# A change to a kernel

A Trainium2 kernel in Tile. Each change is traced through the code before it is run; then its result is given, and at the end why.

## The inputs

From the reference program:

~~~python
D_MODEL = 1024
BATCH = 1
SEQ = 256
DEPTH = 2
N_MIXERS = 4
GROUP_WIDTH = D_MODEL // N_MIXERS
HEADS = 4
HEAD_DIM = GROUP_WIDTH // HEADS
CONV_WIDTH = 3
SGU_CHUNK = 128
GLA_KEY_DIM = HEAD_DIM // 2
GLA_GATE_RANK = 16
GLA_GATE_NORMALIZER = 16.0
LA_CHUNK = 16
D_FF = 2816
N_EXPERTS = 8
TOP_K = 2
D_FF_EXPERT = 3584
N_MOD = 6
N_DENSE_LAYERS = (DEPTH + 1) // 2
N_MOE_LAYERS = DEPTH // 2
EPS = 1e-6
PROJ_SIZES = (
    GROUP_WIDTH, GROUP_WIDTH, GROUP_WIDTH,
    GROUP_WIDTH, GROUP_WIDTH,
    HEADS * GLA_KEY_DIM, HEADS * GLA_KEY_DIM, GROUP_WIDTH,
    GLA_GATE_RANK, GROUP_WIDTH,
    GROUP_WIDTH, GROUP_WIDTH, GROUP_WIDTH, GROUP_WIDTH,
)
IN_PROJ_WIDTH = sum(PROJ_SIZES)
N_HEADS = 16
HEAD_DIM_2 = D_MODEL // N_HEADS
HD = N_HEADS * HEAD_DIM_2
ROT_DIM = HEAD_DIM_2 // 4
ROPE_THETA = 500000.0
Q_BLOCK = 128
N_KV_GROUPS = 2
HEADS_PER_GROUP = N_HEADS // N_KV_GROUPS
CMP_LEN = 32
CMP_STRIDE = 16
CMP_HIDDEN = 256
SLC_LEN = 64
SLC_TOPK = 16
WIN = 512
def setup_inputs(seed=0):
    out = dict(first_inputs(seed))
    for name, value in second_inputs(seed + 1).items():
        if name != "x":
            out[name + "_2"] = value
    return out
def setup_inputs(seed=0):
    import zlib
    import numpy as np
    out = dict(_drawn_inputs(seed))
    spreads = {}
    factors = {'norm_ffn_g': 3.015,
     'sgu_norm_g': 8.0,
     'sgu_b': 8.0,
     'gla_b_gate': 5.515,
     'gla_norm_g': 7.513,
     'hgrn_lower_bounds': 3.35,
     'hgrn_norm_g': 8.0,
     'a_norm_2': 4.768,
     'a_b_f_2': 2.891,
     'a_q_gain_2': 8.0,
     'a_k_gain_2': 7.142,
     'kv_norm_2': 8.0,
     'kc_pe_2': 22.148,
     'vc_pe_2': 63.003,
     'kc_gain_2': 8.0,
     'ks_gain_2': 8.0,
     'kw_gain_2': 8.0,
     'b_norm_2': 8.0,
     'b_b_gate_2': 46.884,
     'b_q_gain_2': 8.0,
     'f_norm_2': 2.698,
     'f_conv_b_2': 5.654}
    for name, (base, spread) in spreads.items():
        noise = np.random.default_rng([zlib.crc32(name.encode()), seed]).standard_normal(out[name].shape)
        drawn = base * np.exp(spread * noise) if base else spread * noise
        out[name] = jnp.asarray(drawn.astype(out[name].dtype))
    for name, factor in factors.items():
        out[name] = (out[name] * factor).astype(out[name].dtype)
    return out
~~~

## The kernel

This version passes the check below. Parts that the changes do not touch are left out, as marked.

~~~python
from contextlib import ExitStack, contextmanager
import numpy as np
import concourse.bass as bass
import concourse.tile as tile
from concourse import mybir
from concourse._compat import with_exitstack
FT = mybir.dt.float32
FR = mybir.dt.float32r
BF = mybir.dt.bfloat16
I32 = mybir.dt.int32
U32 = mybir.dt.uint32
AF = mybir.ActivationFunctionType
OP = mybir.AluOpType
AX = mybir.AxisListType
P = 128
T = 256
D = 1024
NE = 8
# ... lines 19 to 32 left out
        self.at, self.parts, self.n, self.early = {}, [], 0, 0
# ... lines 34 to 38 left out
        self.at[name] = (self.n, a.shape[1])
# ... lines 40 to 42 left out
        return np.ascontiguousarray(np.concatenate(self.parts, 1).astype(np.float32, copy=False))
# ... lines 44 to 129 left out
    rows = np.concatenate([np.arange(512), 512 + _PAIRS, 768 + _PAIRS])
# ... lines 131 to 163 left out
class Stream:
# ... lines 165 to 170 left out
        self.held = 0
        self.across, self.AHEAD, self.pinned = False, -1, 0
        self.lent, self.other, self.until = [], [], 0
    def lend(self, tiles):
        self.lent += tiles
        self.load(self.held + self.RAW)
    def add(self, ap, halves=True):
# ... lines 178 to 192 left out
    def split_to(self, n, pool=False):
        n = min(n, self.SPLIT - self.pinned) - sum(self.across <= self.units[h // 2][1] for h in range(self.used, self.cut))
        while n > 0 and self.cut < 2 * len(self.units):
            u, h = divmod(self.cut, 2)
            if self.units[u][1]:
# ... lines 198 to 201 left out
                hi = self.splitp.tile([P, 1024], FR, name="hi", tag="hi")
                lo = self.splitp.tile([P, 1024], FR, name="lo", tag="lo")
# ... lines 204 to 212 left out
        for _ in range(2):
# ... lines 214 to 222 left out
        before, self.AHEAD = self.AHEAD, -1
# ... lines 224 to 243 left out
class Core:
# ... lines 245 to 253 left out
        self.part = ExitStack()
        self.mine = self.part.enter_context(tc.tile_pool(name="first", bufs=1, side="right"))
        self.psum = pool("psum", bufs=8, space=bass.MemoryType.PSUM)
# ... lines 257 to 271 left out
        ps = self.ps("warm")
        for _ in range(n):
# ... lines 274 to 282 left out
    def ps(self, name="ps"):
        self.names += 1
        return self.psum.tile([P, 512], FT, name=f"{name}{self.names}", tag="ps")
    def w(self, shape, name, dtype=FT, bufs=1):
        self.names += 1
        n = 4 * int(np.prod(shape[1:]))
        tag = next(t for t in self.classes if t >= n)
        if self.own and tag == 4096:
            return self.own.pool.tile(shape, dtype, name=f"{name}_{self.names}", tag="own", bufs=5)
        return self.work.tile(shape, dtype, name=f"{name}_{self.names}", tag=f"c{tag}", bufs=self.classes[tag])
# ... lines 293 to 299 left out
    def aside(self, shape, name, dtype, tag):
        if self.own:
            return self.w(shape, name, dtype)
        self.names += 1
        return self.nrm.tile(shape, dtype, name=f"{name}{self.names}", tag=tag, bufs=2)
    def phase(self, name, side="left", **classes):
        self.shut()
        self.open = ExitStack()
        self.classes = {int(k[1:]): n for k, n in classes.items()}
        self.work = self.open.enter_context(self.tc.tile_pool(name=name, bufs=1, reuse_waits="tile", side=side))
    def col(self, cols, sb, name, shape=None):
# ... lines 311 to 313 left out
    def cc(self, name):
        return self.col(self.kc, self.consts, name)
# ... lines 316 to 322 left out
    def split_of(self, src, shape, tag, hi_eng="v", bufs=1):
        hi = self.w(shape, tag + "h", FR, bufs)
        lo = self.w(shape, tag + "l", FR, bufs)
        self.split_into(hi, lo, src, hi_eng)
        return hi, lo
    def split_into(self, hi, lo, src, hi_eng="v"):
        if hi_eng == "v":
            self.nc.vector.tensor_copy(hi, src)
        else:
            self.nc.scalar.copy(hi, src)
        self.nc.vector.tensor_tensor(lo, src, hi.bitcast(FT), op=OP.subtract)
# ... lines 334 to 350 left out
                self.nrm.tile([P, D], FT, name=f"xn{self.names}", tag="xn", bufs=2))
    def turn_rows(self, xn, c):
        ps = self.ps("tr").rearrange("p (k t) -> p k t", k=4)
        for k in range(4):
            self.nc.tensor.transpose(ps[:, k], xn[:, (4 * c + k) * P:(4 * c + k + 1) * P], self.cc("ident"))
        return ps
    def feat(self, tt, c, ps, gain, shift):
        nc, v = self.nc, self.nc.vector
        j = 4 * c
        hi, lo = (h[:, j:j + 4, tt * P:(tt + 1) * P] for h in self.hT)
# ... lines 361 to 370 left out
        late = c == 0 and shift is not None
# ... lines 372 to 381 left out
    def feats(self, gain, shift=None, early=False):
        def rows(tt, r, xn, n):
# ... lines 384 to 386 left out
            else:
                if tt and n:
                    self.nc.vector.tensor_scalar(xn[:, s], self.x[:, tt, s], r, None, op0=OP.mult)
                else:
                    self.nc.scalar.activation(xn[:, s], self.x[:, tt, s], AF.Copy, scale=r)
        return rows, lambda tt, c, ps: self.feat(tt, c, ps, gain, shift), early
    def summed(self, tt, row, n):
        st, xn = row
        s = slice(n * 512, (n + 1) * 512)
        self.nc.scalar.activation(xn[:, s], self.x[:, tt, s], AF.Square, accum_out=st[:, n:n + 1])
        if n == 0:
            self.nc.vector.tensor_scalar(st[:, 2:3], st[:, 0:1], 1.0 / D, EPS, op0=OP.mult, op1=OP.add)
    def scaled(self, tt, row, then):
        st, xn = row
        self.rms(st[:, 3:4], st[:, 1:2], 1.0 / D, st[:, 2:3])
        for n in range(2):
            then[0](tt, st[:, 3:4], xn, n)
    def normed(self, then):
        rows = [self.rows() for _ in range(2)]
        for tt in range(2):
            for n in range(2):
                self.summed(tt, rows[tt], n)
        for tt in range(2):
            self.scaled(tt, rows[tt], then)
        yield
        ps = [[self.turn_rows(xn, c) for c in range(2)] for _, xn in rows]
        yield
        for tt in range(2):
# ... lines 415 to 418 left out
    def close(self, acc, items, gate, then, gap=None):
        rows = [self.rows() for _ in range(2)] if then else None
        m = len(items) // 2
        rest = []
        for tt in range(2):
            for n in range(2):
                for i, (g, half, first, last) in enumerate(items):
# ... lines 426 to 429 left out
                if not then:
                    t, c = slice(tt * P, (tt + 1) * P), slice(n * 512, (n + 1) * 512)
# ... lines 432 to 459 left out
    def feat_mm(self, ps, half):
        hi, lo = self.hT
        wh, wl = (t.rearrange("p (k c) -> p k c", k=8) for t in half)
        for k in range(8):
            self.mm3(ps, (wh[:, k], wl[:, k]), (hi[:, k], lo[:, k]), k == 0, k == 7)
    def tok_half(self, tt):
        hi, lo = self.hT
# ... lines 467 to 470 left out
        s = slice(tt * P, (tt + 1) * P)
        for j in range(8):
            wh, wl = self.firsts[j // 4 * 2:][:2]
            self.mm3(self.first[tt][:, :256], (hi[:, j, s], lo[:, j, s]), (wh[:, j % 4], wl[:, j % 4]), j == 0, j == 7)
# ... lines 475 to 477 left out
        ps = self.ps("fu")
# ... lines 479 to 488 left out
    def tok_halves(self):
        hi, lo = self.hT
        ps = [self.ps("tu"), self.ps("tu")]
        for h in range(2):
# ... lines 493 to 495 left out
            for tt in range(2):
                for k in range(4):
                    j, s = 4 * h + k, slice(tt * P, (tt + 1) * P)
                    self.mm3(ps[tt][:, :256], (hi[:, j, s], lo[:, j, s]), (wh[:, k], wl[:, k]), j == 0, j == 7)
        return ps
    def narrow(self, ap, n, queue=None):
        raw = self.w([P, 8, n], "nw", FT, 1)
# ... lines 503 to 505 left out
    def narrow_mm(self, wt, n):
        hi, lo = self.hT
        ps = self.ps("nr")[:n, :T]
        for k in range(8):
            self.mm3(ps, (wt[0][:, k], wt[1][:, k]), (hi[:, k], lo[:, k]), k == 0, k == 7)
        return ps
    def down_half(self, acc, g, half, first, last, tt, n):
        s, c = slice(tt * P, (tt + 1) * P), slice(n * 512, (n + 1) * 512)
        self.mm3(acc[tt][n], (g[0][:, s], g[1][:, s]), (half[0][:, c], half[1][:, c]), first, last)
    def down(self, acc, g, half, first, last):
        for tt in range(2):
            for n in range(2):
                self.down_half(acc, g, half, first, last, tt, n)
    def setup(self):
        nc, a, keep = self.nc, self.a, self.keep
        self.kc, self.kv = constants(), vectors(SHAPES)
        self.x = keep.tile([P, 2, D], FT, name="x")
        self.consts = keep.tile([P, self.kc.n], FT, name="consts")
        self.vecs = keep.tile([P, self.kv.n], FT, name="vecs")
        self.tables(nc.scalar, True)
        nc.scalar.dma_start(self.x, a["x"].rearrange("(t p) d -> p t d", p=P))
        self.hT = (keep.tile([P, 8, T], FR, name="hTh"), keep.tile([P, 8, T], FR, name="hTl"))
# ... lines 528 to 532 left out
        self.eps = keep.tile([P, 1], FT, name="eps")
        self.cT = self.mine.tile([P, 8], FT, name="cT")
# ... lines 535 to 538 left out
        self.modc = self.mine.tile([P, 2, 48], FT, name="modc")
        self.gs = self.mine.tile([P, 2, 2, 8], FT, name="gs")
        nc.gpsimd.memset(self.eps, EPS)
    def tables(self, queue, early):
        for t, cols, n in ((self.vecs, self.kv, "vecs"), (self.consts, self.kc, "consts")):
            c = slice(cols.early) if early else slice(cols.early, cols.n)
            queue.dma_start(t[:, c], self.a[n][:, c])
    def setup_late(self):
        nc = self.nc
        names = ["aqgain", "akgain", "kcgain", "ksgain", "kwgain", "bqgain"] + [n + l for n in ("glag", "hgg") for l in "01"]
        self.gains = self.keep.tile([P, len(names)], FT, name="gains")
        for i, n in enumerate(names):
            nc.gpsimd.tensor_scalar(self.gains[:, i:i + 1], self.vv(n), -0.5, None, op0=OP.mult)
        self.gain = {n: self.gains[:, i:i + 1] for i, n in enumerate(names)}
        nc.gpsimd.tensor_copy(self.identb, self.cc("ident"))
        nc.gpsimd.tensor_copy(self.negb, self.cc("causneg"))
        nc.gpsimd.tensor_copy(self.placeb, self.cc("place"))
        nc.gpsimd.tensor_copy(self.oneb, self.cc("one"))
        nc.gpsimd.memset(self.zerob, 0.0)
    def ada(self, l, g):
        nc = self.nc
        ps = self.ps("ada")
# ... lines 561 to 572 left out
        nc.scalar.copy(row, ps)
        tr = self.ps("adt")
        for b in range(4):
            nc.tensor.transpose(tr[:, b * P:(b + 1) * P], row[:, b * P:(b + 1) * P], self.cc("ident"))
# ... lines 577 to 585 left out
        if g > 0:
# ... lines 587 to 589 left out
            for h in range(2):
                gp = self.ps("gate")
                nc.tensor.matmul(gp, self.cc("ident")[:, 32 * (j0 + h):32 * (j0 + h) + 1].to_broadcast([P, P]), row,
                                 start=True, stop=True)
                c = slice(h * 512, (h + 1) * 512)
# ... lines 595 to 608 left out
    def lower_bounds(self):
        nc = self.nc
        t = self.w([P, 3, 2], "lb")
        self.lb = self.mine.tile([P, 2, 2], FT, name="lbs")
# ... lines 613 to 625 left out
    def linear(self, q, scale, masks, k, la, v, gain, gated, out):
        nc, w = self.nc, self.w
        ve, m = nc.vector, nc.tensor.matmul
        nt = k.shape[1]
# ... lines 630 to 634 left out
        for i in range(nt):
            ve.tensor_tensor_scan(b[:, i], self.cc("reset"), la[:, i], 0.0, op0=OP.mult, op1=OP.add)
# ... lines 637 to 654 left out
        ps = self.ps("lt")
        for tt in range(2):
            for i in range(nt):
                o = (tt * nt + i) * P
                nc.tensor.transpose(ps[:, o:o + P], ku[:, i, tt * P:(tt + 1) * P], self.cc("ident"))
        nc.scalar.copy(kut.rearrange("p a f -> p (a f)"), ps[:, :2 * nt * P])
        ps = [self.ps("lsc") for _ in range(hg)]
        for tt in range(2):
            s = slice(tt * P, (tt + 1) * P)
            for i in range(nt):
                o = (tt * nt + i) * P
                for h in range(hg):
                    r = slice(h * kd, (h + 1) * kd)
                    m(ps[h][:, o:o + P], kk[r, i, s], qq[r, i, s], start=True, stop=True)
        sc = [t[:, i:i + 2 * nt] for t in [w([P, 4, P], "lsc") for _ in range(2)] for i in range(0, 4, 2 * nt)]
        for h in range(hg):
            ve.tensor_tensor(sc[h], ps[h][:, :2 * nt * P].rearrange("p (a i) -> p a i", i=P),
                             self.cc("chunk")[:, None, :].to_broadcast([P, 2 * nt, P]), op=OP.mult)
        vx = w([P, 2, 2, 256], "vx")
        for i in range(2):
            ve.tensor_scalar(vx[:, i], v, self.cc("parity")[:, i:i + 1], None, op0=OP.mult)
# ... lines 676 to 681 left out
        ve.tensor_tensor(dec.rearrange("p (a n) -> p a n", a=nt), b.rearrange("p a (n j) -> p a n j", j=16)[:, :, :, 15],
                         self.cc("reset")[:, None, :16].to_broadcast([P, nt, 16]), op=OP.mult)
        ps = [self.ps("lkv") for _ in range(4)]
        st = [w([P, 64, 16], "lst") for _ in range(nt)]
        for i in range(nt):
            for tt in range(2):
                o = (i * 2 + tt) * P
                for h in range(hg):
                    hh = i * hg + h
                    for r in range(4):
                        s = slice(32 * r, 32 * r + 32)
# ... lines 693 to 695 left out
        for i in range(nt):
            for r in range(4):
# ... lines 698 to 701 left out
                else:
                    nc.scalar.copy(o, s)
            self.names += 1
            d = self.mine.tile([P, 64, 16], FT, name=f"ldec{self.names}", tag="row", bufs=3)
            nc.scalar.copy(d, dec[:, None, i * 16:(i + 1) * 16].to_broadcast([P, 64, 16]))
            ve.tensor_tensor_scan(f2(st[i]), f2(d), f2(st[i]), 0.0, op0=OP.mult, op1=OP.add)
        yield
        po = self.ps("lo").rearrange("p (a t) -> p a t", a=2)
        m(f(po).rearrange("p (a b) -> p a b", a=4), self.zerob.to_broadcast([P, P]), self.identb[:, None, :].to_broadcast([P, 4, P]),
          start=True, stop=False)
        for tt in range(2):
            s = slice(tt * P, (tt + 1) * P)
# ... lines 714 to 718 left out
        for n in range(1, 16):
            s = slice(n * 16, (n + 1) * 16)
# ... lines 721 to 726 left out
        m(ms, self.cc("mean64"), f(sq), start=True, stop=True)
# ... lines 728 to 731 left out
        self.split_into(out[0], out[1], y)
        yield
    def mixers(self, l, fill):
        nc, v = self.nc, self.nc.vector
        yh = self.w([P, 8, T], "yh", FR)
        yl = self.w([P, 8, T], "yl", FR)
# ... lines 738 to 741 left out
        def tok(ps, tag):
            t = self.w([P, 2, 256], tag)
            for tt in range(2):
                nc.scalar.copy(t[:, tt], ps[tt][:, :256])
            return t
        def whole(ps, tag):
            t = self.w([P, 2, T], tag)
            nc.scalar.copy(t, ps)
            return t
        hi = tok(self.first, "hi_")
# ... lines 752 to 764 left out
        ps = unit()
# ... lines 766 to 775 left out
        g1 = self.linear(hq, 1.0, self.cc("halves"), kf, laf, hi, self.gain[f"hgg{l}"], sg, (yh[:, 6:8], yl[:, 6:8]))
        next(g1)
        ps = self.ps("la")
# ... lines 779 to 787 left out
        v.tensor_scalar(scq, self.cc("quarter"), 32 ** -0.5, None, op0=OP.mult)
# ... lines 789 to 791 left out
        ps = self.tok_unit()
# ... lines 793 to 795 left out
        for tt in range(2):
# ... lines 797 to 799 left out
        for tt in range(2):
# ... lines 801 to 806 left out
        ps = self.ps("sgm").rearrange("p (a t) -> p a t", a=2)
# ... lines 808 to 819 left out
        self.split_into(yh[:, 2:4], yl[:, 2:4], ys)
        ps = unit()
        v.tensor_tensor(z, ps, z, op=OP.mult)
# ... lines 823 to 830 left out
        ps = unit()
        v.tensor_tensor(cv, ps, cv, op=OP.mult)
        next(g2)
        self.split_into(yh[:, 0:2], yl[:, 0:2], cv)
        return yh, yl, g1, g2
    def mixer_weights(self, l, queue):
# ... lines 837 to 839 left out
        w = self.w([P, 4, P], "sguw", FT, 1)
        queue.dma_start(w, a["sgu_w"][l])
        g = self.w([P, 256], "sgug", FT, 1)
        queue.dma_start(g, a["sgu_g"][l:l + 1, :].partition_broadcast(P).rearrange("p a d -> p (a d)"))
        b = self.w([P, 2, P], "sgub", FT, 1)
# ... lines 845 to 847 left out
        nc.vector.tensor_tensor(w, w, self.cc("upto")[:, None, :].to_broadcast([P, 4, P]), op=OP.mult)
        yield next(wag), w, g, b
    def residual(self, acc, gate, tt, n, tmp, eng=None):
        v = self.nc.vector
        s = slice(n * 512, (n + 1) * 512)
# ... lines 853 to 857 left out
    def accs(self):
        return [[self.ps("acc") for _ in range(2)] for _ in range(2)]
    def project(self, y, gate, then, order=range(8), between=lambda: None, acc=None, gap=None, close=None):
        k0 = 8 - self.TAIL
        if acc is None:
            acc = self.accs()
            for i, k in enumerate(order[:k0]):
# ... lines 865 to 870 left out
    def gated_ffn(self, pair, fill, gate, then, hT=None, gap=None):
# ... lines 872 to 874 left out
        for j in range(n):
# ... lines 876 to 879 left out
            if j == n - 1:
                g.append(pair(j, a, b))
# ... lines 882 to 885 left out
            if j < n - 1:
                g.append(pair(j, a, b))
# ... lines 888 to 891 left out
        return self.close(acc, [(*t, False, i == 3) for i, t in enumerate(items)], gate, then, gap)
# ... lines 893 to 918 left out
    def routing(self, l, n):
        nc = self.nc
        gain, shift = self.gs[:, l, n], self.modc[:, l, 24 * n:24 * n + 8]
        rows = []
        for cols, name in ((gain, "gr"), (shift, "sr")):
            rows.append(self.w([P, D], name))
            self.spread(rows[-1], cols)
        bias, weight = self.w([P, 8], "rb"), self.w([P, 8, 8], "rw")
        ps = self.ps("rb")[:, :8]
        for k in range(8):
            nc.tensor.matmul(ps, shift[:, k:k + 1].to_broadcast([P, P]), self.router[:, k], start=k == 0, stop=k == 7)
        nc.scalar.copy(bias, ps)
        nc.gpsimd.tensor_tensor(weight, self.router, gain[:, :, None].to_broadcast([P, 8, 8]), op=OP.mult)
        return rows, weight, bias
    def close_routed(self, acc, items, gate, mod, _):
# ... lines 934 to 936 left out
        rows = [self.rows() for _ in range(2)]
        hs = [[t.rearrange("p a b -> p (a b)")[:, tt * D:(tt + 1) * D] for tt in range(2)] for t in self.hT]
        junk, lg = self.ps("sq"), self.ps("lg")
        logits, idx = self.w([P, 2, 8], "logit"), self.w([P, 2, 8], "idx", U32)
        self.routes = self.keep.tile([P, 64], FT, name="routes")
        self.top, self.rank = (self.routes[:, i:i + 16].rearrange("p (t e) -> p t e", t=2) for i in (0, 16))
        self.hot = self.routes[:, 32:].rearrange("p (t i e) -> p t i e", t=2, i=2)
        self.sel = self.keep.tile([P, 2, 8], BF, name="sel")
        def turn(tt, n):
            ps = self.turn_rows(self.x[:, tt], n)
            t = self.nrm.tile([P, 4, P], FT, name=f"xt{tt}{n}", tag="tf", bufs=2)
            nc.scalar.copy(t, ps)
            yield
            for k in range(4):
                m(lg[:, 8 * tt:8 * tt + 8], t[:, k], weight[:, 4 * n + k], start=n + k == 0, stop=n + k == 4)
            yield
# ... lines 953 to 956 left out
        def split(tt, n):
            s = slice(n * 512, (n + 1) * 512)
            self.split_into(hs[0][tt][:, s], hs[1][tt][:, s], rows[tt][1][:, s], "s")
        def scaled(tt):
            st, xn = rows[tt]
            self.rms(st[:, 3:4], st[:, 1:2], 1.0 / D, st[:, 2:3])
            for n in range(2):
                s = slice(n * 512, (n + 1) * 512)
                v.scalar_tensor_tensor(xn[:, s], xn[:, s], st[:, 3:4], shift[:, s], op0=OP.mult, op1=OP.add)
        turns = [turn(tt, n) for tt in range(2) for n in range(2)]
        for tt in range(2):
            st, xn = rows[tt]
            for n in range(2):
                s = slice(n * 512, (n + 1) * 512)
                for i, (g, half, first, last) in enumerate(items):
# ... lines 972 to 979 left out
                self.residual(acc, gate, tt, n, xn, v)
# ... lines 981 to 983 left out
                nc.gpsimd.tensor_tensor(xn[:, s], self.x[:, tt, s], gain[:, s], op=OP.mult)
# ... lines 985 to 989 left out
        self.late = [self.row(None) for _ in range(2)]
        for _ in turns[2]:
            pass
        self.warm(4)
        next(turns[3])
        self.warm(4)
        next(turns[3])
        self.warm(9)
        scaled(1)
        self.s.ahead(1, True)
        top(1)
# ... lines 1001 to 1009 stand in the diff
        m(ps[:, 8:16], self.placeb, self.sel[:, 1], start=False, stop=True)
# ... lines 1011 to 1017 stand in the diff
        nc, v = self.nc, self.nc.vector
        m = nc.tensor.matmul
        top, hot = self.top, self.hot.rearrange("p t i e -> p (t i) e")
        tw = self.w([P, 2, 4], "tw")
        v.tensor_tensor(tw[:, :, 0:2], top[:, :, 0:2], top[:, :, 0:1].to_broadcast([P, 2, 2]), op=OP.subtract)
        nc.scalar.activation(tw[:, :, 0:2], tw[:, :, 0:2], AF.Exp)
        v.tensor_tensor(tw[:, :, 2:3], tw[:, :, 0:1], tw[:, :, 1:2], op=OP.add)
        v.reciprocal(tw[:, :, 3:4], tw[:, :, 2:3])
        v.tensor_tensor(tw[:, :, 0:2], tw[:, :, 0:2], tw[:, :, 3:4].to_broadcast([P, 2, 2]), op=OP.mult)
        self.comb = self.w([P, 2, 8], "comb")
        for tt in range(2):
            v.tensor_scalar(self.comb[:, tt], hot[:, 2 * tt], tw[:, tt, 0:1], None, op0=OP.mult)
            v.scalar_tensor_tensor(self.comb[:, tt], hot[:, 2 * tt + 1], tw[:, tt, 1:2], self.comb[:, tt],
                                   op0=OP.mult, op1=OP.add)
        ps = self.ps("all")
        for tt in range(2):
            m(ps[:, 0:8], self.oneb.to_broadcast([P, P]), self.sel[:, tt], start=tt == 0, stop=tt == 1)
        most = self.w([P, 1], "most")
# ... lines 1036 to 1082 stand in the diff
            wh, wl = (t.rearrange("p (k c) -> p k c", k=2) for t in half())
            for k in range(2):
                j = 2 * q + k
                self.mm3(ps, (xg[0][:, j], xg[1][:, j]), (wh[:, k], wl[:, k]), j == 0, j == 7)
        return ps
    def chunk_gate(self, a, b):
        s = self.aside([P, 512], "es", FT, "xn")
        self.nc.scalar.activation(s, a, AF.Silu)
        self.nc.vector.tensor_tensor(s, b, s, op=OP.mult)
        return s
    def chunk_turn(self, s):
        ps = self.ps("et")
        for k in range(4):
            self.nc.tensor.transpose(ps[:, k * P:(k + 1) * P], s[:, k * P:(k + 1) * P], self.cc("ident"))
        hi, lo = self.w([P, 4, P], "egh", FR), self.w([P, 4, P], "egl", FR)
        f = lambda t: t.rearrange("p k t -> p (k t)")
        self.split_into(f(hi), f(lo), ps, "s")
        return hi, lo
# ... lines 1101 to 1105 left out
    def chunk_step(self, y, g, w, n, k, first, last):
        s = slice(n * 512, (n + 1) * 512)
        self.mm3(y[n], (g[0][:, k], g[1][:, k]), (w[0][:, s], w[1][:, s]), first and k == 0, last and k == 3)
    def scatter(self, y, pt, comb):
        nc, v = self.nc, self.nc.vector
        hi, lo = self.w([P, D], "yh", FR), self.w([P, D], "yl", FR)
        def split(*halves):
            parts = [slice(n * 512, (n + 1) * 512) for n in halves]
            for n, s in zip(halves, parts):
                v.tensor_tensor(y[n], y[n], self.gate[1, 2][:, s], op=OP.mult)
            for n, s in zip(halves, parts):
                nc.scalar.copy(hi[:, s], y[n])
            for n, s in zip(halves, parts):
                v.tensor_tensor(lo[:, s], y[n], hi[:, s].bitcast(FT), op=OP.subtract)
        def move(tt, n):
            s = slice(n * 512, (n + 1) * 512)
            ps = self.ps("sc")
            for i, t in enumerate((hi, lo)):
                nc.tensor.matmul(ps, pt[:, tt * P:(tt + 1) * P], t[:, s], start=i == 0, stop=i == 1)
            x = self.x[:, tt, s]
            v.scalar_tensor_tensor(x, ps, comb[tt], x, op0=OP.mult, op1=OP.add)
# ... lines 1127 to 1137 stand in the diff
        def finish():
            nonlocal y, moves
            e, c, g, p = prev
            if c == 0:
                y = [self.ps("y"), self.ps("y")]
            self.chunk_down(y, g, half, c == 0, c == 6)
            if c == 6:
                split, move = self.scatter(y, p, comb(e))
# ... lines 1146 to 1156 stand in the diff
                if prev:
                    prev = (prev[0], prev[1], self.chunk_turn(prev[2]), prev[3])
                b = self.chunk_mm(xg, half)
# ... lines 1160 to 1180 stand in the diff
        split, move = self.scatter(y, pt, comb(NE - 1))
        for k in range(4):
            self.chunk_step(y, g, w[k], 0, k, False, True)
        split(0)
        for k in range(4):
            self.chunk_step(y, g, w[k], 1, k, False, True)
            if k == 2:
                move(0, 0)
# ... lines 1189 to 1197 left out
    def over(self, hs):
        assert not self.s.other
        n = self.nc.values_load(self.most[0:1, 0:1], min_val=0, max_val=T)
        self.more.close()
        self.own = self.stack("over")
        with self.tc.If(n > P):
            with self.tc.For_i(0, NE, 1) as expert:
                self.overflow(expert, hs)
        self.own.close()
        self.own = None
    def overflow(self, e, hs):
        nc = self.nc
        rc = self.w([P, 2, 2], "rc")
        for i, t in enumerate((self.rank, self.comb)):
            for tt in range(2):
                nc.vector.tensor_copy(rc[:, i, tt:tt + 1], t[:, tt, bass.ds(e, 1)])
        col = lambda i: [rc[:, i, tt:tt + 1] for tt in range(2)]
        def halves(name, c):
            for i in range(4):
                raw = self.w([P, D], "oraw")
                nc.sync.dma_start(raw, self.a[name][bass.ds(e, 1), 2 * c + i // 2, :, i % 2 * D:(i % 2 + 1) * D]
# ... lines 1219 to 1225 stand in the diff
            a = self.chunk_mm(xg, halves("moe1", c).__next__)
            b = self.chunk_mm(xg, halves("moe3", c).__next__)
            self.chunk_down(y, self.chunk_turn(self.chunk_gate(a, b)), halves("moe2", c).__next__, c == 0, c == 6)
        split, move = self.scatter(y, pt, col(1))
        split(0, 1)
        for tt in range(2):
            for n in range(2):
                move(tt, n)
# ... lines 1234 to 1237 left out
    def inv_guess(self, y, ms):
        nc = self.nc
        t = self.w(list(y.shape), "ir")
# ... lines 1241 to 1248 left out
    def mean_norm(self, ps, gain, n=2 * T):
# ... lines 1250 to 1252 left out
    def mean_norm_in_two(self, ps, gain, n=2 * T):
# ... lines 1254 to 1258 left out
    def mean_norm_steps(self, ps, gain, n=2 * T):
# ... lines 1260 to 1262 left out
        nc.scalar.copy(o, ps[:, :n])
# ... lines 1264 to 1266 left out
        nc.tensor.matmul(ms[:, :n], self.cc("mean64"), sq, start=True, stop=True)
# ... lines 1268 to 1271 left out
        for i, g in enumerate(gains):
            c = slice(i * n // len(gains), (i + 1) * n // len(gains))
            nc.vector.scalar_tensor_tensor(o[:, c], o[:, c], g, sq[:, c], op0=OP.mult, op1=OP.mult)
        yield o
    def combined(self, fg, ag):
        nc, v = self.nc, self.nc.vector
        rows, junk = [], []
        then = self.feats(None, early=True)
        def half(tt, n, eng):
            s = slice(n * 512, (n + 1) * 512)
            eng.tensor_tensor(rows[tt][1][:, s], self.x[:, tt, s], fg[:, s], op=OP.mult)
        def square(tt, n, x):
            st, xn = rows[tt]
            s = slice(n * 512, (n + 1) * 512)
            nc.scalar.activation(junk[0], self.x[:, tt, s] if x else xn[:, s], AF.Square,
                                 accum_out=st[:, n:n + 1] if x else st[:, 2 + n:3 + n])
        def first(tt, n, eng):
            if not rows:
                rows.extend(self.rows() for _ in range(2))
                junk.append(self.ps("sq"))
# ... lines 1292 to 1294 left out
        def norm(tt):
            st, xn = rows[tt]
            self.names += 1
            e = self.nrm.tile([P, 4], FT, name=f"st{self.names}", tag="st", bufs=4)
# ... lines 1299 to 1303 left out
            for n in range(2):
                s = slice(n * 512, (n + 1) * 512)
                v.scalar_tensor_tensor(xn[:, s], xn[:, s], e[:, 2:3], ag[:, s], op0=OP.mult, op1=OP.mult)
        def second():
# ... lines 1308 to 1311 left out
            for _ in norm(0):
# ... lines 1313 to 1316 left out
            late = norm(1)
            next(late)
            rest = self.turned(0, rows[0][1], then)
            rest[0]()
            next(late, None)
# ... lines 1322 to 1331 left out
    def forgetting(self, last, next_norm):
# ... lines 1333 to 1337 left out
        def v_unit(u):
# ... lines 1339 to 1341 left out
            for tt in range(2):
                nc.scalar.copy(vt[:, tt, u * 256:(u + 1) * 256], ps[tt][:, :256])
# ... lines 1344 to 1363 left out
        hot = self.w([P, 16], "hot", FR)
        v.tensor_copy(hot, self.cc("hot"))
        cneg = self.w([P, T], "cneg", FR)
        lf, x, tmp = (self.w([48, T], n) for n in ("lf", "lfx", "lft"))
        nc.gpsimd.memset(cneg.bitcast(FT), 0.0)
# ... lines 1369 to 1373 left out
        v.tensor_tensor_scan(x, self.cc("one")[:48].to_broadcast([48, T]), lf, 0.0, op0=OP.mult, op1=OP.add)
        v.tensor_scalar(cneg[:48], x, -8.0, None, op0=OP.mult)
        v.scalar_tensor_tensor(cneg[32:48], x[32:48], -8.0, cneg[32:48].bitcast(FT), op0=OP.mult, op1=OP.subtract)
# ... lines 1377 to 1386 left out
        def scores(t):
            ps = [self.ps("s") for _ in range(2)]
            c = (t % 2) * T
            for q0, o, n in ((0, 0, P), (P, P, T)):
                for hh in range(2):
                    r = slice(hh * 64, (hh + 1) * 64)
# ... lines 1393 to 1399 left out
        parts = [(hh, tt, 2 * hh + tt, slice(tt * P, (1 + 2 * tt) * P)) for hh in range(2) for tt in range(2)]
        def expo(t):
            ps = st[t]
            nm = self.w([P, 3, 4], "nm")
            pr = [self.w([P, 3 * P], "p") for _ in range(2)]
# ... lines 1405 to 1417 left out
        def turn(t):
            pt = []
            for hh in range(2):
                ps = self.ps("pt")
                for b in range(3):
                    nc.tensor.transpose(ps[:, b * P:(b + 1) * P], st[t][0][hh][:, b * P:(b + 1) * P], self.cc("ident"))
                o = self.w([P, 3 * P], "pT")
                nc.scalar.copy(o, ps[:, :3 * P]) if hh else v.tensor_copy(o, ps[:, :3 * P])
                pt.append(o)
            st[t] = pt
        def values(t):
            pt = st.pop(t)
            ps = self.ps("o")
            vh = lambda tt, hh: vt[:, tt, (2 * t + hh) * 64:(2 * t + hh + 1) * 64]
            for o, b, tt, f, l in ((0, 0, 0, True, True), (P, 1, 0, True, False), (P, 2, 1, False, True)):
                for hh in range(2):
                    m(ps[hh * 64:(hh + 1) * 64, o:o + P], vh(tt, hh), pt[hh][:, b * P:(b + 1) * P], start=f, stop=l)
            self.split_into(oh[:, t], ol[:, t], ps[:, :T], "s")
# ... lines 1436 to 1442 left out
        oh, ol = self.w([P, 8, T], "oh", FR), self.w([P, 8, T], "ol", FR)
# ... lines 1444 to 1449 left out
        for t, unit in enumerate((keys(2), queries(2), keys(3), queries(3), v_unit(2), v_unit(3), downs(0, 1), downs(2),
# ... lines 1451 to 1462 left out
            if 0 <= t - 1 < 8:
                turn(t - 1)
# ... lines 1465 to 1469 left out
    def angles(self):
# ... lines 1471 to 1477 left out
        g.tensor_scalar(ang, ang, self.cc("inv"), None, op0=OP.mult)
        self.cos = self.mine.tile([P, T], FT, name="cos")
        self.sin = self.mine.tile([P, T], FT, name="sin")
        magic = 12582912.0
        for o, quarter in ((self.sin, 0.0), (self.cos, 0.25)):
# ... lines 1483 to 1485 left out
            for i, c in enumerate((6.28125, 1.93500518798828125e-3, 3.0199159819567528e-7)):
# ... lines 1487 to 1494 left out
    def rope(self, q, cos, sin, n, reps):
        nc, v = self.nc, self.nc.vector
        ps = self.ps("rp")
        nc.tensor.matmul(ps[:, :reps * n], self.cc("rot"), q, start=True, stop=True)
# ... lines 1499 to 1504 left out
    def compress(self, raw):
# ... lines 1506 to 1514 left out
        blk = [self.w([P, 16, 2, 16], "blk") for _ in range(2)]
        for i, n in enumerate(("kc", "vc")):
            pe = self.vv(n + "pe")
            nc.gpsimd.memset(blk[i][:, :, :, 15:16], 0.0)
            for g in range(2):
                for par in range(2):
                    r = slice(par * 64, (par + 1) * 64)
# ... lines 1522 to 1527 left out
        ps = self.ps("cmp")
# ... lines 1529 to 1538 left out
        nc.scalar.copy(x, ps[:64, :256])
# ... lines 1540 to 1547 left out
        ps = self.ps("cmt")
        for h in range(2):
            nc.tensor.transpose(ps[:, h * 64:(h + 1) * 64], x[:, h * P:(h + 1) * P], self.cc("ident")[:64, :64])
        v.tensor_copy(hid.rearrange("p h i n -> p (h i n)"), ps[:, :P])
        yield
        ps = self.ps("kc")
# ... lines 1554 to 1561 left out
        ps = self.ps("vc")
# ... lines 1563 to 1566 left out
        for s in range(4):
            r = slice(32 * s, 32 * s + 15)
# ... lines 1569 to 1577 left out
    def sparse(self, rows, brow, hT, next_norm):
# ... lines 1579 to 1584 left out
        for tt in range(2):
            nc.scalar.copy(vt[:, tt].rearrange("p b g d -> p (b g d)"), self.first[tt][:, :256])
        ps = self.feat_unit()
        raw = self.w([P, 2, T], "raw")
        nc.scalar.copy(raw.rearrange("p a t -> p (a t)"), ps)
        then = self.feats(brow)
        for tt in range(2):
            st, xn = rows[tt]
            for n in range(2):
                then[0](tt, st[:, 3:4], xn, n)
# ... lines 1595 to 1616 left out
        for tt in range(2):
# ... lines 1618 to 1623 left out
        gt = self.w([P, 2, 48], "gt")
        qT, st, cm, ops = {}, {}, {}, {}
        vis = self.cc("cmpvis").rearrange("p (a n) -> p a n", a=2)
        neg = self.cc("cmpneg").rearrange("p (a n) -> p a n", a=2)
        def gates():
            ps = self.ps("gt")
            for tt in range(2):
                nc.tensor.transpose(ps[:, tt * 48:(tt + 1) * 48], e[:, tt * P:(tt + 1) * P], self.cc("ident")[:48, :48])
            v.tensor_scalar(gt, ps[:, :96].rearrange("p (a n) -> p a n", a=2), 1.0, None, op0=OP.add)
            v.reciprocal(gt, gt)
        gates4 = gt.rearrange("p a (b g t) -> p a b g t", b=3, g=2)
        def compressed(u):
            ps = [self.ps("c") for _ in range(2)]
            for tt in range(2):
                for ti in range(2):
                    for g in range(2):
                        r = slice(g * 64, (g + 1) * 64)
# ... lines 1641 to 1666 left out
        def compressed_turn(u):
            ps = self.ps("ct")
            e = cm[u][0]
            for tt in range(2):
                nc.tensor.transpose(ps[:, tt * P:(tt + 1) * P], e[:, tt].rearrange("p s n -> p (s n)"), self.cc("ident"))
            o = self.w([P, T], "pct")
            nc.scalar.copy(o, ps[:, :T])
            cm[u] = o
        def scores(t, tt):
            u, ti = divmod(t, 2)
            n = (1 + tt) * P
            pss = [self.ps("s")[:, :2 * n].rearrange("p (b k) -> p b k", b=2) for _ in range(2)]
            for g in range(2):
                r = slice(g * 64, (g + 1) * 64)
# ... lines 1681 to 1696 left out
        def turn(t, tt):
            pr, nm = st[t, tt]
            n = (1 + tt) * P
            pr = pr.rearrange("p g b k -> p (g b k)")
            o = self.w([P, 4 * n], "pT")
            for h in range(1 + tt):
                ps = self.ps("pt")
                for b in range(4):
                    nc.tensor.transpose(ps[:, b * P:(b + 1) * P], pr[:, (4 * h + b) * P:(4 * h + b + 1) * P], self.cc("ident"))
                c = slice(h * 512, (h + 1) * 512)
                v.tensor_copy(o[:, c], ps) if h else nc.scalar.copy(o[:, c], ps)
            v.reciprocal(nm[:, 2], nm[:, 2])
            v.tensor_tensor(nm[:, 3].rearrange("p g b -> p b g"), nm[:, 2].rearrange("p g b -> p b g"),
                            gates4[:, tt, 1:3, :, t], op=OP.mult)
            st[t, tt] = o, nm
        def values(t, tt):
            pt, nm = st[t, tt]
            ps = self.ps("o")[:, :256].rearrange("p (b g d) -> p b g d", b=2, g=2)
            for b in range(2):
                for g in range(2):
                    for kt in range(1 + tt):
                        j = (2 * g + b) * (1 + tt) + kt
                        m(ps[:, b, g], pt[:, j * P:(j + 1) * P], vt[:, kt, b, g], start=kt == 0, stop=kt == tt)
# ... lines 1720 to 1725 left out
        def fold(t, tt):
            u, ti = divmod(t, 2)
# ... lines 1728 to 1731 left out
            m(ps, st.pop((t, tt)), self.cc("ident"), start=False, stop=True)
            if tt:
                self.split_into(oh[:, t], ol[:, t], ops.pop(t)[:, :T], "s")
        q = [turning(self.gain["bqgain"]) for _ in range(4)]
# ... lines 1736 to 1761 left out
        more = [[] for _ in range(20)]
        for i, u in ((0, 1), (1, 1), (2, 1), *((2 + j, 2) for j in range(5)), *((6 + j, 3) for j in range(5))):
            more[i].append((query, u))
        for i in range(3):
            more[i].append((keys,))
        acc, outs = [], []
        def downs(tt, k):
            if k == 0:
                acc.append([self.ps("acc") for _ in range(2)])
# ... lines 1771 to 1776 left out
        for i, tt, k in ((11, 0, 0), (11, 0, 1), (12, 0, 2), (13, 0, 3), (15, 1, 0), (15, 1, 1), (16, 1, 2), (17, 1, 3)):
            more[i].append((downs, tt, k))
        for i, u in ((3, 0), (4, 1), (7, 2), (11, 3)):
            for j, f in enumerate((compressed, compressed_shares, compressed_turn)):
                more[i + j].append((f, u))
        seq = [(t, tt) for t in range(8) for tt in range(2)]
        for i in range(len(seq) + 3):
# ... lines 1784 to 1787 left out
            if 0 <= i - 1 < 16:
                turn(*seq[i - 1])
            if 0 <= i - 2 < 16:
                values(*seq[i - 2])
            for f, *u in more[i]:
# ... lines 1793 to 1797 left out
    def conv_ffn(self, l, then, hT=None):
        def angles():
            g = self.angles()
            next(g)
            for _ in range(12):
# ... lines 1803 to 1806 left out
    def plan(self):
# ... lines 1808 to 1815 left out
        def ffn(up0, up1, dn, n):
            nonlocal units
            for j in range(11):
                units.append((up0(j), True))
                some(n[2 * j])
                units.append((up1(j), True))
                some(n[2 * j + 1])
                if j > 1:
                    units.append((dn(j - 2), True))
            units += [(dn(9), True), (dn(10), True)]
        for l in range(2):
            for i, n in zip((9, 10, 0, 1, 2, 4, 3, 11, 8, 5, 6, 7), self.FILL[4 * l]):
                if l and i == 9:
                    some(*self.FILL[3])
                units.append((a["w_in"][l, i], True))
# ... lines 1831 to 1886 left out
        many = (n for part in self.FILL for n in part)
# ... lines 1888 to 1931 left out
        rows = self.conv_ffn(0, self.feats(self.row(a["kvg"]), early=True), kT)
# ... lines 1933 to 1945 left out
def body(ctx, tc, a, out, stop=None):
# ... lines 1947 to 1960 left out
~~~

## The check

Each version is built for the chip and then run in the instruction-level simulator with its race detector on. The run must end, and the outputs must be finite and agree with the reference within bounds. A version can fail by a data race, a semaphore race, a deadlock, NaN or inf, wrong values, a read of memory that it has not written, or a refusal by the build. The simulator fills memory that was never written with NaN and refuses most reads of bytes that still belong to an earlier tile. Tile gives a tile its slot at its first write; tiles of one tag take their slots in the order in which the code first writes them, while other ready work may be reordered; a deadlock over slots is found when the kernel is built.

## Change 1, to the kernel above

~~~diff
--- before.py
+++ after.py
@@ -1001,9 +1001,9 @@
         v.tensor_tensor(self.hot, self.cc("iota")[:, None, None, :8].to_broadcast([P, 2, 2, 8]),
                         idx[:, :, 0:2, None].to_broadcast([P, 2, 2, 8]), op=OP.is_equal)
         v.tensor_tensor(self.sel, self.hot[:, :, 0], self.hot[:, :, 1], op=OP.add)
-        self.phase("moe", "right", c64=10, c256=1, c1024=3, c2048=4, c4096=4)
+        self.phase("moe", "right", c64=10, c256=1, c1024=2, c2048=5, c4096=6)
         self.more = self.stack("more")
-        self.s.lend([[self.more.pool.tile([P, 2048], FT, name=f"more{i}")] for i in range(5)] + [self.late])
+        self.s.lend([[self.more.pool.tile([P, 2048], FT, name=f"more{i}")] for i in range(4)] + [self.late])
         ps = self.ps("rank")
         m(ps[:, 0:8], self.placeb, self.sel[:, 0], start=True, stop=True)
         m(ps[:, 8:16], self.oneb.to_broadcast([P, P]), self.sel[:, 0], start=True, stop=False)
@@ -1011,7 +1011,7 @@
         self.warm(4)
         split(1, 0)
         v.tensor_copy(self.rank, ps[:, :16].rearrange("p (a e) -> p a e", a=2))
-        pl = self.places([self.rank[:, tt, 0:1] for tt in range(2)])
+        pl = self.places(self.ranks(0) + self.ranks(1))
         split(1, 1)
         return hs, pl
     def weights(self):
@@ -1036,47 +1036,36 @@
         self.most = self.w([P, 1], "mosti", I32)
         v.tensor_reduce(most, ps[:, 0:8], axis=AX.X, op=OP.max)
         v.tensor_copy(self.most, most)
+    def ranks(self, e):
+        return [self.rank[:, tt, e:e + 1] for tt in range(2)]
     def places(self, rank, base=0.0):
-        pl = self.w([P, 2, P], "pl", FR)
-        for tt in range(2):
-            self.nc.vector.tensor_scalar(pl[:, tt], self.cc("iota"), base - 1024, rank[tt], op0=OP.add, op1=OP.is_equal)
+        n = len(rank) // 2
+        pl = self.w([P, 2, n, P], "pl", FR)
+        for i, r in enumerate(rank):
+            self.nc.vector.tensor_scalar(pl[:, i % 2, i // 2], self.cc("iota"), base - 1024, r, op0=OP.add, op1=OP.is_equal)
         return pl
-    def turn_places(self, pl):
+    def turn_places(self, pl, i=0):
         pt = self.aside([P, T], "pt", FR, "tf")
         ps = self.ps("plt")
         for tt in range(2):
-            self.nc.tensor.transpose(ps[:, tt * P:(tt + 1) * P], pl[:, tt].bitcast(FT), self.cc("ident"))
+            self.nc.tensor.transpose(ps[:, tt * P:(tt + 1) * P], pl[:, tt, i].bitcast(FT), self.cc("ident"))
         self.nc.scalar.copy(pt, ps[:, :T])
         return pt
-    def gather(self, pl, h, steps=True):
+    def gather(self, pl, h):
         nc = self.nc
-        out = (self.w([P, 8, P], "xh", FR), self.w([P, 8, P], "xl", FR))
-        rows = []
-        def collect(c):
-            s = slice(c * 512, (c + 1) * 512)
-            ps = self.ps("ga")
-            for i in range(4):
-                tt, part = divmod(i, 2)
-                nc.tensor.matmul(ps, pl[:, tt], h[part][tt][:, s], start=i == 0, stop=i == 3)
-            rows.append(self.aside([P, 512], "gr", FT, "xn"))
-            nc.scalar.copy(rows[c], ps)
-        def turn(c):
-            ps = self.ps("gt")
-            for k in range(4):
-                nc.tensor.transpose(ps[:, k * P:(k + 1) * P], rows[c][:, k * P:(k + 1) * P], self.cc("ident"))
-            hi, lo = (o[:, 4 * c:4 * c + 4].rearrange("p k t -> p (k t)") for o in out)
-            self.split_into(hi, lo, ps, "s")
-        collect(0)
-        if steps:
-            yield
-            turn(0)
-        collect(1)
-        if steps:
-            yield
-        else:
-            turn(0)
-        turn(1)
-        yield out
+        n = pl.shape[2]
+        out = [(self.w([P, 8, P], "xh", FR), self.w([P, 8, P], "xl", FR)) for _ in range(n)]
+        for c in range(0, 8, 4 // n):
+            ps = self.ps("ga").rearrange("p (k e t) -> p k e t", e=n, t=P)
+            for k in range(4 // n):
+                f = slice((c + k) * P, (c + k + 1) * P)
+                for i in range(4):
+                    tt, part = divmod(i, 2)
+                    nc.tensor.matmul(ps[:, k], h[part][tt][:, f], pl[:, tt], start=i == 0, stop=i == 3)
+            for e, (hi, lo) in enumerate(out):
+                s = slice(c, c + 4 // n)
+                self.split_into(hi[:, s], lo[:, s], ps[:, :, e], "s")
+            yield out
     def chunk_mm(self, xg, half):
         ps = self.ps("h")
         for q in range(4):
@@ -1127,11 +1116,10 @@
         return split, move
     def experts(self, hs, pl, late, done):
         nc = self.nc
-        rank = lambda e: [self.rank[:, tt, e:e + 1] for tt in range(2)]
         comb = lambda e: [self.comb[:, tt, e:e + 1] for tt in range(2)]
         half = self.s.half
         self.s.ahead(2)
-        xg, = self.gather(pl, hs, False)
+        *_, xgs = self.gather(pl, hs)
         pt = None
         prev = y = nxt = None
         moves = []
@@ -1146,11 +1134,14 @@
                 split(0, 1)
                 moves = [(move, tt, n) for tt in range(2) for n in range(2)]
         for e in range(NE):
+            xg = xgs[e % 2]
             for c in range(7):
                 a = self.chunk_mm(xg, half)
                 for move, *m in moves:
                     move(*m)
                 moves = []
+                if e == NE - 1 and c == 2:
+                    self.over(hs)
                 if pt is None:
                     pt = self.turn_places(pl)
                     self.weights()
@@ -1160,21 +1151,22 @@
                 s = self.chunk_gate(a, b)
                 if prev:
                     finish()
-                if e < NE - 1:
+                if e < NE - 1 and e % 2:
+                    if c == 2:
+                        npl = self.places(self.ranks(e + 1) + self.ranks(e + 2))
                     if c == 3:
-                        npl = self.places(rank(e + 1))
-                    if c == 4:
-                        npt = self.turn_places(npl)
                         nxt = self.gather(npl, hs)
-                    if c > 3:
+                    if c > 2:
                         ready = next(nxt)
+                if e < NE - 1 and c == 4:
+                    npt = self.turn_places(npl if e % 2 else pl, 1 - e % 2)
                 prev = (e, c, s, pt)
-                if e == NE - 1 and c == 0:
-                    self.over(hs)
                 if e == NE - 1 and c == 4:
                     late()
             if e < NE - 1:
-                xg, pt = ready, npt
+                pt = npt
+                if e % 2:
+                    xgs, pl = ready, npl
         g = self.chunk_turn(prev[2])
         self.exp_ln()
         w = self.s.halves(4)
@@ -1219,7 +1211,7 @@
                                   .rearrange("o p f -> (o p) f"))
                 yield self.split_of(raw, [P, D], "os", "s")
         pl = self.places(col(0), float(P))
-        *_, xg = self.gather(pl, hs)
+        *_, (xg,) = self.gather(pl, hs)
         pt = self.turn_places(pl)
         y = [self.ps("y"), self.ps("y")]
         for c in range(7):
~~~

### Trace

1. Hunks in order.
 - `phase("moe")`: c1024 3→2, c2048 4→5, c4096 4→6. Lent 8 KiB tiles go from 5 to 4.
 - `close_routed`: `pl` now covers experts 0 and 1.
 - `ranks`, `places`, `turn_places`: `pl` becomes `[P, 2, n, P]`, which is 2048 bytes at n=2 and 1024 at n=1.
 - `gather`: the operands are swapped, so there is no copy to `gr` and no transpose. `xh`/`xl` are made n times, with PSUM tag `ps`.
 - `experts`: one gather per pair of experts. `over` moves from the end of c=0 to c=2 of expert 7, between `a` and `b`.
 - `overflow`: unpacks `(xg,)`.

2. Space. Old: 640+256+3072+8192+16384 = 28544, plus 40960 lent, gives 69504. New: 640+256+2048+10240+24576 = 37760, plus 32768, gives 70528. Growth is 1024 bytes per partition. Once `more` closes, `own` takes 5×4096 = 20480, and 37760+20480 = 58240 is below 70528. Other pools live at this point are in left-out lines, so the full total cannot be formed.

3. Indices of `places`. The list is [e tt0, e tt1, e+1 tt0, e+1 tt1]. `pl[:, i % 2, i // 2]` gives i=0→(0,0), 1→(1,0), 2→(0,1), 3→(1,1), so dim 1 is the token tile and dim 2 the expert. `self.rank` is written by `v.tensor_copy(self.rank, ps[:, :16]...)` on the line before the first `places`, for all eight experts. With `col(0)` there are two entries, n=1, and `pl[:, tt, 0]` is filled. Every byte read has been written.

4. Matmul shapes. `matmul(ps[:, k], h[part][tt][:, f], pl[:, tt])` contracts 128 tokens. The stationary operand is 128 tokens × 128 features; the moving one is 128 tokens × (n·128). The result is features × (expert, slot).
 - At n=2, `ps` is `[P, 2, 2, 128]`, and each k fills 256 of the 512 columns. At n=1 it is `[P, 4, 1, 128]`.
 - The output stays within one bank and both operands are FR in SBUF.
 - `h` is `[[hi tt0, hi tt1], [lo tt0, lo tt1]]`, so `h[part][tt]` is the right pick.
 - c runs 0, 2, 4, 6 and writes `hi[:, c:c+2]` from features c and c+1, the layout that `xg[0][:, j]` reads.
 - Could the swap lose precision? `pl` holds 0 or 1, and `h` is already split into FR parts, so the selected hi and lo are summed in fp32 PSUM as before and split again.

5. Accumulation in one bank. Does `start` for k=1 damage k=0? The Trainium skill's PSUM page says `first_mm` clears the bits of the whole bank but not the data. The group for k=0 has its four matmuls finished before k=1 starts, so nothing further accumulates onto it. The k=1 columns are overwritten, then added to. Closed.

6. Evacuation. `split_into(hi[:, s], lo[:, s], ps[:, :, e], "s")` has shapes `[P, 4//n, P]` on all sides. ScalarE reads PSUM and writes SBUF. VectorE takes one PSUM input and one SBUF input, within the PSUM page's limit of one PSUM tensor input. The ScalarE copy for e=1 may become ready beside the VectorE subtraction for e=0 in the same bank. The tile framework orders two engines on one bank of one tile, which closes the collision question.

7. Generator counts. With n=2 there are four yields, each after its split. For e=1, 3, 5, `nxt` is made at c=3 and `next` runs at c=3, 4, 5, 6: four calls for four yields, so no StopIteration and the last quarter is written. `*_, xgs` exhausts the first gather. With n=1 there are two yields, and `*_, (xg,)` unpacks a list of one pair.

8. Pair rotation by hand.
 - e=0: `xgs[0]`, `pt` from index 0 at c=0. At c=4, `npt = turn_places(pl, 1)` serves e=1.
 - e=1: `xgs[1]`. At c=2, `npl` is made for experts 2 and 3; at c=4, `turn_places(npl, 0)` serves e=2. At the end `xgs, pl = ready, npl`.
 - e=5 builds experts 6 and 7. e=6 turns index 1. e=7 uses `xgs[1]` and starts nothing. The indices hold.

9. c4096 slots (6). Does the four-tile gather starve?
 - First gather: tiles A0h, A0l, A1h, A1l (4 live).
 - e=1, c=0: `finish` scatters expert 0 into yh, yl. With A0's last matmul at e=0, c=6, at most six tiles are held.
 - e=1, c=1: the moves run and free yh, yl.
 - e=1, c=3: four new tiles are first written. Live: A1 (2). The 4 free slots suffice.
 - e=2, c=0: scatter of expert 1 needs 2. A1 ended at e=1, c=6, so they are free. e=3 and e=5 repeat this.
 Strict rotation would hand A1's slots to the third and fourth new tiles, so the question turns on the allocator. It takes any slot from a free pool at first write, and A0 and yh/yl are the ones released. Closed.

10. Other tags.
 - c2048 (5): one pair `pl`, last read at even e, c=4, before `npl` at odd e, c=2; and `egh`/`egl`, two per chunk. One plus two pairs is five.
 - `tf` (2): at c=4, `pt` of e is live, while that of e-1 ended with the moves at c=1.
 - `xn` (2): only `es` remains here, fewer users than before.

11. `over` at c=2 of expert 7. What is live? The moves of expert 6 ran at c=1. `y` (2 banks) was started by `finish` at c=1, and `a` holds 1 bank. Inside, `y` takes 2, then `a` and `b` 2: seven banks of eight, with one left for `et`. The `sc` tiles come after `a` and `b` are gone. The open accumulation in outer `y` is in banks that the inner tiles do not share, so its bits survive.
 SBUF inside: `pl` and `pt` take the two c1024 slots. No printed outer c1024 tile is live, since pair `pl` is c2048. `es`, `egh`, `egl` take 3 of 5 c2048. `own` holds xh, xl and three stream pieces (raw, hi, lo): 5 of 5. `yh`/`yl` come after the xg pair is dead.
 `hs` must still be whole: the last gather is at e=5, `over` reads it at c=2, and `late()` follows at c=4.

12. `assert not self.s.other`. Stream bookkeeping with four lent tiles is in left-out lines. `over` now comes after more units have been consumed than before, which gives loans more time to end. Nothing printed shows the assertion failing.

13. Weighing. Indices, shapes, yields and slots all close, and no certain fault was found. The riskiest new access is the four-tile first write at odd e, c=3, closed by `move(*m)` at c=1 together with `c4096=6`. What remains is 1 KiB more space and the unseen stream accounting, both possible build refusals. The forecast is a pass.

Verdict before the run: it passes the check (chance of passing: 80 in 100).

### Result

The version deadlocked.

~~~text
DeadlockException: Deadlock detected!
Tile ga785_13156 (needed by I-13133, BassTileConditionalBlock from kernel.py::1195) is waiting for a slot of tag 'ps' of pool 'psum' (bufs=8); only 3 of that tag's slots are held (by h780_13070, y778_13024, y779_13025), but this control-flow block can't start until as many are free as its body uses.
If the tiles on a line above must be live at the same time, raise bufs= for their tag or give some of them another tag.
  line 1949, in kernel: with tile.TileContext(nc) as tc:
~~~

## Trying a fix

The message says that the conditional block cannot start: `ga785`, the first PSUM tile of its `gather`, lacks a `ps` slot, while `h780`, `y778` and `y779` hold three of eight. The block needs its body's slots free together, and five were not enough. The line `if e == NE - 1 and c == 2:` sets this off. It calls `over` after `a = self.chunk_mm(xg, half)`, whose `h780` is read only by `chunk_gate` behind the block. `finish` at c=1 opened `y778` and `y779`, which accumulate until c=6. Waiting cannot free them. A repair must start the block with no outer PSUM tile live. The end of c=0 gives that: `chunk_gate` has consumed `a` and `b`, `split(0, 1)` has read expert 6's `y`, and the next `y` does not exist. The start of c=2 would still hold both `y` tiles.

~~~diff
--- before.py
+++ after.py
@@ -1141,6 +1141,4 @@
                     move(*m)
                 moves = []
-                if e == NE - 1 and c == 2:
-                    self.over(hs)
                 if pt is None:
                     pt = self.turn_places(pl)
@@ -1162,4 +1160,6 @@
                     npt = self.turn_places(npl if e % 2 else pl, 1 - e % 2)
                 prev = (e, c, s, pt)
+                if e == NE - 1 and c == 0:
+                    self.over(hs)
                 if e == NE - 1 and c == 4:
                     late()
~~~

At the end of c=0 all eight `ps` slots can become free, and the kernel before the change started its block there. The pending moves keep only `yh` and `yl`, in c4096, while the body takes its 4 KiB tiles from `own`. The last pair `pl` ended at e=6, so c2048 is free too. The main risk is `assert not self.s.other`: the loans, now four tiles and `self.late`, must end by this earlier point, and their accounting is left out. Passing is more likely than not. Chance of passing: 77 in 100.

The patched version passed the check.

The run confirms that the block finds its slots at the end of c=0, and the printed assertion held there; the patched version was not run on a chip. The patch cures the fault for the check and gives up only the later position of `over`; both hunks were tested together. The forecast's "keep only `yh` and `yl`" is false: the pending moves also read expert 6's `pt`. Its "accumulate until c=6" stops short: the last chunk's `chunk_step` calls add to expert 7's `y` after the loop. Its "must start the block with no outer PSUM tile live" is stronger than the runs show: three held slots were too many and none held was enough. No other printed place needs mending.

## Why change 1 failed

The rule comes from the message: a control-flow block "can't start until as many are free as its body uses". Before the change, the call stood after `prev = (e, c, s, pt)` at c=0, where no printed `ps` tile was held across the block. The body's printed lines write 30 tiles on that tag. That the block wants all eight slots is likely, but not printed.

On a chip. The build stops while the instructions are being ordered, so no program exists and nothing reaches a chip.

The trace in hindsight. Step 11 went wrong. It named the right holders, two banks of `y` and one of `a`, then concluded "seven banks of eight, with one left for `et`". It assumed that the inner tiles take slots one by one beside the outer ones, by their smallest live set. The check wants the slots that the whole body uses before the block starts.

The lines to read were `with self.tc.If(n > P):` and the loop body under it, against `bufs=8`, together with the new position of the call.

Step 12 argued that the later call "gives loans more time to end", which no printed line shows; the patched version passed with the earlier call. Step 13 repeated step 11's result with "slots all close" and left only space and stream accounting as risks. The byte sums of step 2 recount correctly.

To carry over. When a call that opens a Tile control-flow block is moved, list the tiles of each tag that are live across the new position and released only by later code, and compare the free slots with what the whole body uses, not with its smallest live set.
